# Start-up of the first SSD layer: pacing of the opening weight loads, order of the cumulative-sum matmuls among the first projections, and vector-engine weight splits

A Trainium2 kernel in raw Bass, reviewed for correctness before it was run.

## The reference

~~~python
import math
import jax, jax.numpy as jnp
from jax import lax
import numpy as np
D_MODEL = 1024
BATCH = 1
SEQ = 256
DEPTH = 4
N_MIXERS = 3
N_SSD = (DEPTH + 2) // 3
N_SC = (DEPTH + 1) // 3
N_NA = DEPTH // 3
SSD_EXPAND = 2
SSD_D_INNER = SSD_EXPAND * D_MODEL
SSD_HEAD_DIM = 64
SSD_HEADS = SSD_D_INNER // SSD_HEAD_DIM
SSD_GROUPS = 8
SSD_STATE = 128
SSD_CONV = 5
SSD_CHUNK = 128
SSD_CONV_DIM = SSD_D_INNER + 2 * SSD_GROUPS * SSD_STATE
SSD_IN_DIM = SSD_D_INNER + SSD_CONV_DIM + 2 * SSD_HEADS
DT_MIN = 1e-3
DT_MAX = 1e-1
SC_CONV = 3
GRID_W = 64
NA_HEADS = 16
NA_HEAD_DIM = D_MODEL // NA_HEADS
NA_WIN_ROWS = 8
NA_WIN_COLS = 16
NA_QCOL_BLOCK = 16
NA_KEY_COLS = NA_QCOL_BLOCK + NA_WIN_COLS
FFN_DIM = 4 * D_MODEL
EPS = 1e-5
kernel_name = 'hybrid_ssd_shortconv_natten_encoder'
def layer_norm(x, g, b):
    xf = x.astype(jnp.float32)
    mu = jnp.mean(xf, axis=-1, keepdims=True)
    var = jnp.mean(jnp.square(xf - mu), axis=-1, keepdims=True)
    y = (xf - mu) * lax.rsqrt(var + EPS)
    return y.astype(x.dtype) * g + b
def grouped_rmsnorm(y, w):
    shp = y.shape
    yg = y.reshape(shp[:-1] + (SSD_GROUPS, shp[-1] // SSD_GROUPS)).astype(jnp.float32)
    yg = yg * lax.rsqrt(jnp.mean(jnp.square(yg), axis=-1, keepdims=True) + EPS)
    return yg.reshape(shp).astype(y.dtype) * w
def depthwise_conv(x, w):
    k = w.shape[0]
    return lax.conv_general_dilated(
        x, w[:, None, :].astype(x.dtype), window_strides=(1,), padding=[(k // 2, k // 2)],
        dimension_numbers=('NWC', 'WIO', 'NWC'), feature_group_count=x.shape[-1])
def ssd_chunked(xs, dt, a_coef, bm, cm):
    seq = xs.shape[0]
    nc = seq // SSD_CHUNK
    hpg = SSD_HEADS // SSD_GROUPS
    xdt = (xs * dt[..., None]).reshape(nc, SSD_CHUNK, SSD_GROUPS, hpg, SSD_HEAD_DIM)
    a = (dt * a_coef).astype(jnp.float32).reshape(nc, SSD_CHUNK, SSD_GROUPS, hpg)
    a_cs = jnp.cumsum(a, axis=1)
    bc = bm.reshape(nc, SSD_CHUNK, SSD_GROUPS, SSD_STATE)
    cc = cm.reshape(nc, SSD_CHUNK, SSD_GROUPS, SSD_STATE)
    lower = jnp.tril(jnp.ones((SSD_CHUNK, SSD_CHUNK), dtype=bool))
    seg = a_cs[:, :, None] - a_cs[:, None, :]
    decay = jnp.exp(jnp.where(lower[None, :, :, None, None], seg, -jnp.inf))
    cb = jnp.einsum('clgn,csgn->clsg', cc, bc)
    y_diag = jnp.einsum('clsg,clsgk,csgkp->clgkp', cb, decay, xdt)
    decay_to_end = jnp.exp(a_cs[:, -1:] - a_cs)
    states = jnp.einsum('csgn,csgk,csgkp->cgkpn', bc, decay_to_end, xdt)
    chunk_decay = jnp.exp(a_cs[:, -1])
    def step(carry, inp):
        st, dec = inp
        return carry * dec[..., None, None] + st, carry
    init = jnp.zeros(states.shape[1:], states.dtype)
    _, prev = lax.scan(step, init, (states, chunk_decay))
    y_off = jnp.einsum('clgn,cgkpn,clgk->clgkp', cc, prev, jnp.exp(a_cs))
    return (y_diag + y_off).reshape(seq, SSD_HEADS, SSD_HEAD_DIM).astype(xs.dtype)
def run_ssd(xs, dt, a_coef, bm, cm):
    return lax.map(lambda t: ssd_chunked(t[0], t[1], a_coef, t[2], t[3]), (xs, dt, bm, cm))
def ssd_mixer(x, w_in, conv_w, conv_b, dt_bias, a_log, d_skip, norm_w, w_out):
    bsz, seq, _ = x.shape
    zxbcdt = x @ w_in
    z = zxbcdt[..., :SSD_D_INNER]
    xbc = zxbcdt[..., SSD_D_INNER:SSD_D_INNER + SSD_CONV_DIM]
    dt_raw = zxbcdt[..., SSD_D_INNER + SSD_CONV_DIM:]
    xbc = jax.nn.silu(depthwise_conv(xbc, conv_w) + conv_b)
    gn = SSD_GROUPS * SSD_STATE
    xs = xbc[..., :SSD_D_INNER].reshape(bsz, seq, SSD_HEADS, SSD_HEAD_DIM)
    bm = xbc[..., SSD_D_INNER:SSD_D_INNER + gn].reshape(bsz, seq, SSD_GROUPS, SSD_STATE)
    cm = xbc[..., SSD_D_INNER + gn:].reshape(bsz, seq, SSD_GROUPS, SSD_STATE)
    dt = jax.nn.softplus(dt_raw.reshape(bsz, seq, 2, SSD_HEADS) + dt_bias)
    a_coef = -jnp.exp(a_log)
    y_fwd = run_ssd(xs, dt[:, :, 0], a_coef[0], bm, cm)
    flip = lambda t: jnp.flip(t, axis=1)
    y_bwd = flip(run_ssd(flip(xs), flip(dt[:, :, 1]), a_coef[1], flip(bm), flip(cm)))
    y = y_fwd + y_bwd + d_skip[:, None] * xs
    y = y.reshape(bsz, seq, SSD_D_INNER) * jax.nn.silu(z)
    return grouped_rmsnorm(y, norm_w) @ w_out
def short_conv_mixer(x, w_in, conv_w, w_out):
    d = x.shape[-1]
    bch = x @ w_in
    b_gate, c_gate, h = bch[..., :d], bch[..., d:2 * d], bch[..., 2 * d:]
    return (b_gate * depthwise_conv(c_gate * h, conv_w)) @ w_out
def na_mixer(x, w_qkv, rpb, w_out):
    bsz, seq, d = x.shape
    rows = seq // GRID_W
    wr = min(NA_WIN_ROWS, rows)
    nqb = GRID_W // NA_QCOL_BLOCK
    qkv = (x @ w_qkv).reshape(bsz, rows, GRID_W, 3, NA_HEADS, NA_HEAD_DIM)
    q = qkv[:, :, :, 0] * (NA_HEAD_DIM ** -0.5)
    k = qkv[:, :, :, 1]
    v = qkv[:, :, :, 2]
    r = jnp.arange(rows)
    key_rows = jnp.clip(r - wr // 2, 0, rows - wr)[:, None] + jnp.arange(wr)
    qcol = (jnp.arange(nqb) * NA_QCOL_BLOCK)[:, None] + jnp.arange(NA_QCOL_BLOCK)
    key_cols = (jnp.clip(qcol[:, 0] - NA_WIN_COLS // 2, 0, GRID_W - NA_KEY_COLS)[:, None]
                + jnp.arange(NA_KEY_COLS))
    col_start = jnp.clip(qcol - NA_WIN_COLS // 2, 0, GRID_W - NA_WIN_COLS)
    in_win = ((key_cols[:, None, :] >= col_start[..., None])
              & (key_cols[:, None, :] < col_start[..., None] + NA_WIN_COLS))
    dr_idx = key_rows - r[:, None] + NA_WIN_ROWS - 1
    dc_idx = jnp.clip(key_cols[:, None, :] - qcol[:, :, None] + NA_WIN_COLS - 1,
                      0, 2 * NA_WIN_COLS - 2)
    bias = rpb[:, dr_idx[:, None, None, :, None], dc_idx[None, :, :, None, :]]
    bias = jnp.where(in_win[None, None, :, :, None, :], bias.astype(jnp.float32), -jnp.inf)
    def one(t):
        qs, ks, vs = t
        qb = qs.reshape(rows, nqb, NA_QCOL_BLOCK, NA_HEADS, NA_HEAD_DIM)
        kg = ks[key_rows[:, None, :, None], key_cols[None, :, None, :]]
        vg = vs[key_rows[:, None, :, None], key_cols[None, :, None, :]]
        s = jnp.einsum('rcqhd,rcikhd->hrcqik', qb, kg).astype(jnp.float32) + bias
        shp = s.shape
        p = jax.nn.softmax(s.reshape(shp[:4] + (shp[4] * shp[5],)), axis=-1).reshape(shp)
        o = jnp.einsum('hrcqik,rcikhd->rcqhd', p.astype(vs.dtype), vg)
        return o.reshape(rows * GRID_W, NA_HEADS * NA_HEAD_DIM)
    return lax.map(one, (q, k, v)) @ w_out
def sq_relu_mlp(x, w_in, w_out):
    return jnp.square(jax.nn.relu(x @ w_in)) @ w_out
def setup_inputs(seed: int = 0) -> dict:
    key = jax.random.key(seed)
    ks = jax.random.split(key, 24)
    f32 = jnp.float32
    beta = (8.0 * DEPTH) ** -0.25
    nrm = lambda k, shape, scale: jax.random.normal(k, shape, f32) * scale
    x = nrm(ks[0], (BATCH, SEQ, D_MODEL), 1.0)
    ln_mix_g = 1.0 + nrm(ks[1], (DEPTH, D_MODEL), 0.02)
    ln_mix_b = nrm(ks[2], (DEPTH, D_MODEL), 0.02)
    ln_ffn_g = 1.0 + nrm(ks[3], (DEPTH, D_MODEL), 0.02)
    ln_ffn_b = nrm(ks[4], (DEPTH, D_MODEL), 0.02)
    ffn_w_in = nrm(ks[5], (DEPTH, D_MODEL, FFN_DIM), D_MODEL ** -0.5)
    ffn_w_out = nrm(ks[6], (DEPTH, FFN_DIM, D_MODEL), beta * FFN_DIM ** -0.5)
    ssd_w_in = nrm(ks[7], (N_SSD, D_MODEL, SSD_IN_DIM), D_MODEL ** -0.5)
    ssd_conv_w = nrm(ks[8], (N_SSD, SSD_CONV, SSD_CONV_DIM), SSD_CONV ** -0.5)
    ssd_conv_b = nrm(ks[9], (N_SSD, SSD_CONV_DIM), 0.01)
    dt0 = jnp.exp(jax.random.uniform(ks[10], (N_SSD, 2, SSD_HEADS), f32,
                                     math.log(DT_MIN), math.log(DT_MAX)))
    ssd_dt_bias = dt0 + jnp.log(-jnp.expm1(-dt0))
    ssd_a_log = jnp.log(jax.random.uniform(ks[11], (N_SSD, 2, SSD_HEADS), f32, 1.0, 16.0))
    ssd_d = 1.0 + nrm(ks[12], (N_SSD, SSD_HEADS), 0.02)
    ssd_norm_w = 1.0 + nrm(ks[13], (N_SSD, SSD_D_INNER), 0.02)
    ssd_w_out = nrm(ks[14], (N_SSD, SSD_D_INNER, D_MODEL), beta * SSD_D_INNER ** -0.5)
    sc_w_in = nrm(ks[15], (N_SC, D_MODEL, 3 * D_MODEL), D_MODEL ** -0.5)
    sc_conv_w = nrm(ks[16], (N_SC, SC_CONV, D_MODEL), SC_CONV ** -0.5)
    sc_w_out = nrm(ks[17], (N_SC, D_MODEL, D_MODEL), beta * D_MODEL ** -0.5)
    na_w_qkv = nrm(ks[18], (N_NA, D_MODEL, 3 * D_MODEL), D_MODEL ** -0.5)
    na_rpb = nrm(ks[19], (N_NA, NA_HEADS, 2 * NA_WIN_ROWS - 1, 2 * NA_WIN_COLS - 1), 0.02)
    na_w_out = nrm(ks[20], (N_NA, D_MODEL, D_MODEL), beta * D_MODEL ** -0.5)
    return {'x': x, 'ln_mix_g': ln_mix_g, 'ln_mix_b': ln_mix_b, 'ln_ffn_g': ln_ffn_g,
            'ln_ffn_b': ln_ffn_b, 'ffn_w_in': ffn_w_in, 'ffn_w_out': ffn_w_out,
            'ssd_w_in': ssd_w_in, 'ssd_conv_w': ssd_conv_w, 'ssd_conv_b': ssd_conv_b,
            'ssd_dt_bias': ssd_dt_bias, 'ssd_a_log': ssd_a_log, 'ssd_d': ssd_d,
            'ssd_norm_w': ssd_norm_w, 'ssd_w_out': ssd_w_out,
            'sc_w_in': sc_w_in, 'sc_conv_w': sc_conv_w, 'sc_w_out': sc_w_out,
            'na_w_qkv': na_w_qkv, 'na_rpb': na_rpb, 'na_w_out': na_w_out}
def reference(x, ln_mix_g, ln_mix_b, ln_ffn_g, ln_ffn_b, ffn_w_in, ffn_w_out,
              ssd_w_in, ssd_conv_w, ssd_conv_b, ssd_dt_bias, ssd_a_log, ssd_d,
              ssd_norm_w, ssd_w_out, sc_w_in, sc_conv_w, sc_w_out,
              na_w_qkv, na_rpb, na_w_out):
    alpha = (2.0 * DEPTH) ** 0.25
    for i in range(DEPTH):
        kind = i % N_MIXERS
        j = i // N_MIXERS
        if kind == 0:
            h = ssd_mixer(x, ssd_w_in[j], ssd_conv_w[j], ssd_conv_b[j], ssd_dt_bias[j],
                          ssd_a_log[j], ssd_d[j], ssd_norm_w[j], ssd_w_out[j])
        elif kind == 1:
            h = short_conv_mixer(x, sc_w_in[j], sc_conv_w[j], sc_w_out[j])
        else:
            h = na_mixer(x, na_w_qkv[j], na_rpb[j], na_w_out[j])
        x = layer_norm(alpha * x + h, ln_mix_g[i], ln_mix_b[i])
        x = layer_norm(alpha * x + sq_relu_mlp(x, ffn_w_in[i], ffn_w_out[i]),
                       ln_ffn_g[i], ln_ffn_b[i])
    return x
_drawn_inputs = setup_inputs
def setup_inputs(seed=0):
    import zlib
    import numpy as np
    out = dict(_drawn_inputs(seed))
    spreads = {}
    factors = {'ssd_conv_b': 8.0, 'ssd_d': 8.0, 'ssd_norm_w': 7.947, 'na_rpb': 43.934}
    for name, (base, spread) in spreads.items():
        noise = np.random.default_rng([zlib.crc32(name.encode()), seed]).standard_normal(out[name].shape)
        drawn = base * np.exp(spread * noise) if base else spread * noise
        out[name] = __import__('jax').numpy.asarray(drawn.astype(out[name].dtype))
    for name, factor in factors.items():
        out[name] = (out[name] * factor).astype(out[name].dtype)
    return out
~~~

## The kernel before

This version passed the check below.

Parts that the change does not touch are left out, as marked.

~~~python
from contextlib import ExitStack
import concourse.bass as bass
from concourse import mybir
F32 = mybir.dt.float32
F32R = mybir.dt.float32r
ALU = mybir.AluOpType
ACT = mybir.ActivationFunctionType
AX = mybir.AxisListType
P = 128
D = 1024
SEQ = 256
NT = SEQ // P
KT = D // P
DEPTH = 4
ALPHA = (2.0 * DEPTH) ** 0.25
EPS = 1e-5
FFN = 4 * D
DI = 2 * D
HD = 64
HEADS = DI // HD
G = 8
NST = 128
HPG = HEADS // G
TAPS = 5
CONV_DIM = DI + 2 * G * NST
CT = CONV_DIM // P
GW = DI // G
SC_TAPS = 3
GRID_W = 64
ROWS = SEQ // GRID_W
NAH = 16
NAD = D // NAH
WIN_R, WIN_C = 8, 16
RPB_R, RPB_C = 2 * WIN_R - 1, 2 * WIN_C - 1
BLOCK_HEADS = 4
QCOLS = GRID_W // 2
KCOLS = 40
KEYS = ROWS * KCOLS
WINDOW = (ROWS - 1) * RPB_C + KCOLS
WINDOW_PAD = 136
WINDOW_BUFS = 3
UNIT = 2048
COLS = UNIT // KT
RAW = 3
SPLIT = 4
ACTS = 4
HEAD_UNITS = 3
MLP_LAG = 4
AHEAD_OF_NORM = {"ffn": (0, 1), "ssd": (2, 3), "conv": (1, 3), "attn": (2, 3)}
E_SIZE = 3072
E_SLOT = 2 * HPG * SEQ
TINY = 2.0e-38
GONE = -3.0e38
LAYERS = [("ssd", 0), ("conv", 0), ("attn", 0), ("ssd", 1)]
QKV_ORDER = ("vqk", "qkv")
# ... lines 56 to 108 left out
ATT_DENSE, ATT_TURN = attention_order()
# ... lines 110 to 116 left out
def build(nc, x, ln_mix_g, ln_mix_b, ln_ffn_g, ln_ffn_b, ffn_w_in, ffn_w_out, ssd_w_in, ssd_conv_w,
# ... lines 118 to 138 left out
    with ExitStack() as ctx:
        def sb(name, shape, dt=F32):
            return ctx.enter_context(nc.sbuf_tensor(name, shape, dt))
        def sem(name):
            return ctx.enter_context(nc.semaphore(name))
# ... lines 144 to 150 left out
        E = sb("E", [P, 2, E_SIZE])
# ... lines 152 to 172 left out
        dtt = xsT[:, :, :, :].rearrange("p a b c -> p (a b c)")[:, 0:8 * NT * 2 * HEADS].rearrange(
            "p (q t c) -> p q t c", q=8, t=NT)
        cs = sb("cumsum", [P, NT, 2 * HEADS])
        ncs = sb("neg_cumsum", [P, NT, 2 * HEADS])
        csT = sb("cumsum_rows", [2 * HEADS, SEQ])
        to_end = sb("decay_to_end", [P, NT, HEADS])
        from_end = sb("decay_from_end", [P, NT, HEADS])
# ... lines 180 to 186 left out
        rows_dram = nc.dram_tensor("cumsum_dram", [n_ssd, 2 * HEADS, SEQ], F32, kind="Internal").ap()
        Y = [[ctx.enter_context(nc.psum_tensor(f"y{t}{n}", [P, 512], F32)) for n in range(2)] for t in range(NT)]
        A = [ctx.enter_context(nc.psum_tensor(f"acc{n}", [P, 512], F32)) for n in range(2)]
        I = [ctx.enter_context(nc.psum_tensor(f"inner{n}", [P, 512], F32)) for n in range(2)]
        raw_landed = [sem(f"raw_landed{n}") for n in range(RAW)]
        x_landed = [sem(f"x_landed{t}") for t in range(NT)]
        par_landed = [sem(f"par_landed{n}") for n in range(2)]
# ... lines 194 to 236 left out
        w0 = NAH * 2 * KEYS
        windows = flat[:, w0:w0 + WINDOW_BUFS * 2 * WINDOW_PAD].rearrange("p (n z e) -> p n z e", n=WINDOW_BUFS, z=2)
        w0 += WINDOW_BUFS * 2 * WINDOW_PAD
        win_mask = flat[:, w0:w0 + 2 * KCOLS].rearrange("p (z e) -> p z e", z=2)
        score_b = [th[:, n, 0:2 * KEYS] for n in range(2)]
        prob_b = [xsT[:, n, :, :].rearrange("p a b -> p (a b)") for n in range(2)]
        probT_b = [conv[:, n, :, :].rearrange("p a b -> p (a b)") for n in range(2)]
        o_b = [gate[:, :], sq[:, :]]
        col0 = (GRID_W - KCOLS, 0)
        xs_end, xs_own = tri_a[:, 2, :], tri_b[:, 2, :]
        def decay_slot(n):
            return flat[:, (n % 2) * E_SLOT:(n % 2 + 1) * E_SLOT]
        e0 = 2 * E_SLOT
        cross = [flat[:, e0 + n * SEQ:e0 + (n + 1) * SEQ] for n in range(2)]
        e0 += 2 * SEQ
        y_off = flat[:, e0:e0 + 512]
        e0 += 512
        diag_out = flat[:, e0:e0 + P]
        def gate_of(m):
            return flat[:, (m - 1) % 2 * E_SLOT:(m - 1) % 2 * E_SLOT + 512] if m % G == G - 1 else gate[:, :]
        n_par_dmas = (6, (n_ssd - 1) * 6 + 1)
        out_units = [u for u, (kind, _, _) in enumerate(units) if kind in ("so", "co", "no", "fo")]
        in_units = [u for u in range(len(units)) if u not in out_units]
        extra = [names[("fi", HEAD_UNITS - 1) if kind == "ffn" else ("z", 1)] for kind, _, names in subs if kind in ("ffn", "ssd")]
        acc_of = {u: A[k % 2] for k, u in enumerate(u for u in in_units if u not in extra)}
        acc_of.update({u: Y[0][0] for u in extra})
        inner_of = {}
        last_unit = [max(names.values()) for _, _, names in subs]
        def ahead_of_norm(s, t):
            if t and s + 1 < len(subs) and subs[s + 1][0] in ("ssd", "conv"):
                return last_unit[s] + (3 if subs[s + 1][0] == "ssd" else 2)
            return last_unit[s] + AHEAD_OF_NORM[subs[s][0]][t]
        block = ctx.enter_context(nc.Block())
        def load_parameters(engine, j, landed):
            engine.dma_start(ssd_rows[:, j, 0:TAPS, :],
                             ssd_conv_w[j].rearrange("a (c p) -> c a p", p=P)).then_inc(landed, 16)
            engine.dma_start(ssd_rows[:, j, TAPS, :],
                             ssd_conv_b[j].rearrange("(c p) -> c p", p=P)).then_inc(landed, 16)
            engine.dma_start(ssd_rows[0:DI // P, j, TAPS + 1, :],
                             ssd_norm_w[j].rearrange("(c p) -> c p", p=P)).then_inc(landed, 16)
            engine.dma_start(dt_bias[:, j, :], ssd_dt_bias[j:j + 1].rearrange("a b c -> a (b c)")
                             .to_broadcast([P, 2 * HEADS])).then_inc(landed, 16)
            engine.dma_start(a_neg[:, j, :], ssd_a_log[j:j + 1].rearrange("a b c -> a (b c)")
                             .to_broadcast([P, 2 * HEADS])).then_inc(landed, 16)
            engine.dma_start(skip[:, j, :], ssd_d[j:j + 1].to_broadcast([P, HEADS])).then_inc(landed, 16)
        @block.sync
        def _(sp):
            sp.dma_start(xs[:, 0, :], x[0, 0:P, :]).then_inc(x_landed[0], 16)
            for u in range(len(units)):
                if u == 1:
                    sp.dma_start(xs[:, 1, :], x[0, P:2 * P, :]).then_inc(x_landed[1], 16)
                if u == RAW:
                    load_parameters(sp, 0, par_landed[0])
                parts, k, n = weight_parts(u)
                if u >= RAW:
                    sp.wait_ge(w_high_done, u - RAW + 1)
                    sp.wait_ge(w_low_done, u - RAW + 1)
                dst = raw[:, u % RAW, 0:k * n].rearrange("p (k n) -> p k n", k=k)
                if len(parts) == 1:
                    src = parts[0][0]
                    sp.dma_start(dst[:, 0:k // 2, :], src[:, 0:k // 2, :]).then_inc(raw_landed[u % RAW], 16)
                    sp.dma_start(dst[:, k // 2:k, :], src[:, k // 2:k, :]).then_inc(raw_landed[u % RAW], 16)
                else:
                    for src, c0, c1 in parts:
                        sp.dma_start(dst[:, :, c0:c1], src).then_inc(raw_landed[u % RAW], 16)
            last = len(subs) - 1
            for t in range(NT):
                sp.wait_ge(ln_out, 4 * last + 2 * t + 2)
                sp.dma_start(out[0, t * P:(t + 1) * P, :], xs[:, t, :]).then_inc(out_stored, 16)
            sp.wait_ge(out_stored, 16 * NT)
        @block.gpsimd
        def _(pool):
            step = [0]
            def own(ins):
                ins.then_inc(pool_step, 1)
                step[0] += 1
                pool.wait_ge(pool_step, step[0])
            own(nc.gpsimd.memset(ident[:, :], 0.0))
            own(nc.gpsimd.affine_select(out=ident[:, :], in_=ident[:, :], compare_op=ALU.not_equal, fill=1.0,
                                        base=0, pattern=[[-1, P]], channel_multiplier=1))
            nc.gpsimd.memset(half_neg[:, :], -0.5).then_inc(consts, 1)
            own(nc.gpsimd.memset(ones[:, :], 1.0))
            own(nc.gpsimd.affine_select(out=prefix[:, :], in_=ones[:, :], compare_op=ALU.is_ge, fill=0.0,
                                        base=0, pattern=[[1, P]], channel_multiplier=-1))
            own(nc.gpsimd.affine_select(out=suffix[:, :], in_=ones[:, :], compare_op=ALU.is_ge, fill=0.0,
                                        base=0, pattern=[[-1, P]], channel_multiplier=1))
            nc.gpsimd.memset(pad[:, :, :, :], 0.0).then_inc(consts, 1)
            pool.wait_ge(consts, 2)
            pool.wait_ge(x_landed[1], 16)
            for j in range(1, n_ssd):
                load_parameters(pool, j, par_landed[1])
            pool.dma_start(sc_rows[:, :, :], sc_conv_w[0].rearrange("a (c p) -> c a p", p=P)).then_inc(par_landed[1], 16)
            group = [0]
            head = [0]
            def load_gain_bias(s):
                g_src, b_src = (ln_ffn_g, ln_ffn_b) if s % 2 else (ln_mix_g, ln_mix_b)
                if s:
                    pool.wait_ge(ln_out, 4 * s)
                else:
                    pool.wait_ge(w_used, 2)
                pool.dma_start(gb[:, 0, :], g_src[s // 2:s // 2 + 1, :].to_broadcast([P, D])).then_inc(gb_landed, 16)
                pool.dma_start(gb[:, 1, :], b_src[s // 2:s // 2 + 1, :].to_broadcast([P, D])).then_inc(gb_landed, 16)
            def ln_power(s):
# ... lines 340 to 435 left out
        def _(pe):
            acc_count, inn_count = [0], [0]
            freed = {}
            n = dict.fromkeys(["conv", "z", "mlp", "op", "grp", "sc", "qkv", "dt", "opu"], 0)
            def take(bank, freed_by):
                if bank in freed:
                    pe.wait_ge(*freed[bank])
                freed[bank] = freed_by
            def acc_bank(freed_by):
                k = acc_count[0] % 2
                acc_count[0] += 1
                take(("a", k), freed_by)
                return A[k]
            def inner_bank(key, freed_by, ring=(("i", 0), ("i", 1))):
                kind, k = ring[inn_count[0] % len(ring)]
                inn_count[0] += 1
                take((kind, k), freed_by)
                inner_of[key] = {"i": I, "a": A, "y": [Y[t][c] for t in range(NT) for c in range(2)]}[kind][k]
                return inner_of[key]
# ... lines 455 to 458 left out
            def x_half(s, t, half):
                pe.wait_ge(xt_high, 4 * s + 2 * t + half + 1)
                pe.wait_ge(xt_low, 4 * s + 2 * t + half + 1)
            def features(u, bank, ts, arriving, cs=range(2)):
                wh, wl = weights(u)
                span = slice(ts[0] * P, (ts[-1] + 1) * P)
# ... lines 465 to 492 left out
            def dt_features(u):
                wh, wl = weights(u)
                bank = acc_bank((dt_copied, 1))
                n["dt"] += 1
                for k in range(KT):
                    col = k * 2 * HEADS
                    for part, (w, low) in enumerate(((wh, 0), (wh, 1), (wl, 0))):
                        mm = nc.tensor.matmul(bank[0:2 * HEADS, 0:SEQ], w[:, col:col + 2 * HEADS], xT[:, k, low, :],
                                              start=(k == 0 and part == 0), stop=(k == KT - 1 and part == 2))
                used(mm)
            def turn_dt():
                pe.wait_ge(dt_copied, 1)
# ... lines 505 to 508 left out
                mm.then_inc(dt_turned, 1)
            def used(mm):
                mm.then_inc(w_used, 1)
            FORM = {"bc": features, "x": features, "z": tokens, "dt": tokens, "fi": features, "cb": features,
                    "cc": features, "ch": features, "q": features, "k": features, "v": tokens}
            def freed_by(kind):
                if kind in ("bc", "x"):
                    n["conv"] += 1
# ... lines 517 to 533 left out
                return {"cc": sc_c, "ch": sc_prod, "cb": sc_gated}[kind], c
            def project(u, ts, bank=None, arriving=None):
                kind = units[u][0]
                if bank is None:
                    freed = freed_by(kind)
                    bank = Y[0][0] if u in extra else acc_bank(freed)
                in_tokens = {"fi": HEAD_UNITS, "cc": 1, "ch": 1}.get(kind, 0)
                form = tokens if units[u][2] < in_tokens else FORM[kind]
                if form is features:
                    mm = features(u, bank, ts, arriving)
                else:
                    mm = tokens(u, bank, ts, arriving, 2 * HEADS if kind == "dt" else COLS)
                if ts[-1] == NT - 1:
                    used(mm)
                return bank
            def project_half(u, part, banks):
                kind = units[u][0]
                if part == 0:
                    banks[u] = acc_bank(freed_by(kind))
                if FORM[kind] is tokens:
                    mm = tokens(u, banks[u], [part], None, COLS)
                else:
                    mm = features(u, banks[u], range(NT), None, [part])
                if part:
                    used(mm)
            def out_half(s, u, part, first):
                mm = out_part(s, u, n["opu"], first, False, [part])
# ... lines 561 to 577 left out
            def head_units(s, us):
                banks = {}
                for t in range(NT):
                    if t or not early_turn(s):
                        turn_x(s, t)
                    for i, u in enumerate(us):
                        banks[u] = project(u, [t], banks.get(u), arriving=(s, t) if i == 0 else None)
            def out_part(s, u, o, first, last, ts, ks=range(2), cs=range(2)):
                wh, wl = weights(u)
# ... lines 587 to 601 left out
                return mm
            def out_unit(s, u, first=False, between=None):
                o = n["opu"]
                n["opu"] += 1
# ... lines 606 to 610 left out
                else:
                    out_part(s, u, o, first, False, range(NT)).then_inc(w_used, 1)
            def tail(s, us, first=False, between=None):
                o = n["opu"]
                n["opu"] += len(us)
# ... lines 616 to 643 left out
            for s, (kind, j, names) in enumerate(subs):
                if kind == "ffn":
                    last = FFN // COLS - 1
                    head_units(s, [names[("fi", b)] for b in range(HEAD_UNITS)])
                    for b in range(HEAD_UNITS, last + 1):
                        project(names[("fi", b)], range(NT))
                        for q in {HEAD_UNITS: range(HEAD_UNITS - 1), HEAD_UNITS + 1: [HEAD_UNITS - 1]}.get(b, []):
                            o = n["op"] + q
# ... lines 652 to 663 left out
                elif kind == "ssd":
                    n0 = n["grp"]
                    n["grp"] += G
                    if s == 0:
                        for t in range(NT):
                            turn_x(s, t)
                        bank = None
                        for t in range(NT):
                            bank = project(names[("z", 0)], [t], bank, arriving=(s, t))
                        bank = None
                        for t in range(NT):
                            bank = project(names[("z", 1)], [t], bank)
                            turn_ssd_parameters(t)
                        dt_features(names[("dt", 0)])
# ... lines 678 to 681 left out
                    def cumsum():
# ... lines 683 to 685 left out
                        H = HEADS
# ... lines 687 to 690 left out
                        mm.then_inc(cs_acc, 1)
                    def cumsum_rows():
                        pe.wait_ge(cs_copied, n0 // G + 1)
                        bank = inner_bank(("cs_rows", j), (cs_rows, n0 // G + 1))
                        for t in range(NT):
                            mm = nc.tensor.transpose(bank[0:2 * HEADS, t * P:(t + 1) * P], cs[:, t, :], ident[:, :])
                        mm.then_inc(cs_turned, 1)
                    def turn_xs(g):
                        m = n0 + g
                        pe.wait_ge(silu_done, silu_count("x", m))
                        bank = inner_bank(("xs", m), (xs_copied, m + 1), ring=[("i", 1)])
                        for t in range(NT):
                            for c in range(2):
                                mm = nc.tensor.transpose(bank[:, t * GW + c * P:t * GW + (c + 1) * P],
                                                         xsT[:, m % 2, c, t * P:(t + 1) * P], ident[:, :])
                        mm.then_inc(xs_turned, 1)
                    def state_products(g, ring=(("i", 0),)):
                        m = n0 + g
                        pe.wait_ge(silu_done, silu_count("bc", m))
                        bank = inner_bank(("cb", m), (g_done, m + 1), ring)
                        bc = tri_a[:, m % 2, :]
                        for t in range(NT):
                            mm = nc.tensor.matmul(bank[:, t * SEQ:(t + 1) * SEQ], bc[:, t * P:(t + 1) * P],
                                                  bc[:, SEQ:2 * SEQ], start=True, stop=True)
                        mm.then_inc(cb_ready, 1)
                    def cross_chunk(g):
                        m = n0 + g
                        pe.wait_ge(cb_copied, m + 1)
                        pe.wait_ge(xs_scaled, m + 1)
                        bank = inner_bank(("off", m), (off_scaled, m + 1), ring=[("i", 1)])
                        for t in range(NT):
                            mm = nc.tensor.matmul(bank[:, t * GW:(t + 1) * GW], cross[m % 2][:, (1 - t) * P:(2 - t) * P],
                                                  xs_end[:, (1 - t) * GW:(2 - t) * GW], start=True, stop=True)
                        mm.then_inc(off_ready, 1)
                    def scan(g):
                        m = n0 + g
                        pe.wait_ge(g_done, m + 1)
                        pe.wait_ge(xs_copied, m + 1)
                        bank = inner_bank(("yg", m), (y_added, m + 1), ring=[("i", 0)])
                        for h in range(HPG):
                            for t in range(NT):
                                c = t * GW + h * HD
                                mm = nc.tensor.matmul(bank[:, c:c + HD], decay_slot(m)[:, h * SEQ + t * P:h * SEQ + (t + 1) * P],
                                                      tri_b[:, m % 2, c:c + HD], start=True, stop=True)
                        mm.then_inc(yg_ready, 1)
                    def turn_gated(g, ring=(("i", 1),)):
                        m, o = n0 + g, n["op"] + g
                        pe.wait_ge(scaled, m + 1)
                        bank = inner_bank(("op", o), (op_low, o + 1), ring)
                        for c in range(2):
                            for t in range(NT):
                                mm = nc.tensor.transpose(bank[:, c * SEQ + t * P:c * SEQ + (t + 1) * P],
                                                         gate_of(m)[:, t * GW + c * P:t * GW + (c + 1) * P], ident[:, :])
                        mm.then_inc(op_turned, 1)
                    bank = acc_bank(freed_by("bc"))
                    features(names[("bc", 0)], bank, range(NT), None, [0])
                    cumsum()
                    used(features(names[("bc", 0)], bank, range(NT), None, [1]))
                    cumsum_rows()
                    project(names[("x", 0)], range(NT))
                    project(names[("bc", 1)], range(NT))
                    state_products(0)
                    turn_xs(0)
                    project(names[("x", 1)], range(NT))
                    cross_chunk(0)
                    scan(0)
                    for i in range(2, G - 1):
                        project(names[("z", i)], range(NT))
                        if i == 2:
                            if s:
                                pe.wait_ge(y_free, 2 * s)
                            state_products(1, ring=[("y", 2)])
                        else:
                            state_products(i - 1)
                        turn_xs(i - 1)
                        project(names[("bc", i)], range(NT))
                        cross_chunk(i - 1)
                        scan(i - 1)
                        if i == 2:
                            turn_gated(0, ring=[("y", 3)])
                        project(names[("x", i)], range(NT))
                        if i == 2:
                            pe.wait_ge(silu_done, silu_count("z", n0 + 1))
                        out_unit(s, names[("so", i - 2)], first=(i == 2))
                        turn_gated(i - 1)
                    project(names[("bc", G - 1)], range(NT))
                    state_products(G - 2)
                    turn_xs(G - 2)
                    project(names[("x", G - 1)], range(NT))
                    cross_chunk(G - 2)
                    scan(G - 2)
                    bank = project(names[("z", G - 1)], [0])
                    state_products(G - 1, ring=[("a", acc_count[0] % 2)])
                    turn_xs(G - 1)
                    project(names[("z", G - 1)], [1], bank)
                    cross_chunk(G - 1)
                    scan(G - 1)
                    o = n["opu"]
                    n["opu"] += 1
                    out_part(s, names[("so", G - 3)], o, False, False, [0])
                    turn_gated(G - 2)
                    out_part(s, names[("so", G - 3)], o, False, False, [1]).then_inc(w_used, 1)
                    turn_gated(G - 1, ring=[("i", 0)])
                    tail(s, [names[("so", G - 2)], names[("so", G - 1)]])
                    n["op"] += G
                elif kind == "conv":
                    head_units(s, [names[("cc", 0)], names[("ch", 0)]])
                    for b in range(4):
                        if b:
                            project(names[("cc", b)], range(NT))
                            project(names[("ch", b)], range(NT))
                        project(names[("cb", b)], range(NT))
                        if b == 0:
                            pe.wait_ge(sc_tokens, 1)
# ... lines 805 to 813 left out
                else:
# ... lines 815 to 866 left out
                    for what in "qk":
                        project(names[(what, 0)], range(NT))
                    for h in range(NAH):
                        if h == 12:
# ... lines 871 to 899 left out
        def _(act):
            n = dict.fromkeys(["split", "step", "op", "turned", "grp", "conv", "th", "mlp"], 0)
            def split_to(last):
                while n["split"] <= min(last, len(units) - 1):
                    u = n["split"]
                    n["split"] += 1
                    _, k, c = weight_parts(u)
                    act.wait_ge(raw_landed[u % RAW], 32 * (u // RAW + 1))
                    if u >= SPLIT:
                        act.wait_ge(w_used, u - SPLIT + 1)
# ... lines 910 to 1245 left out
        def _(dve):
            n = dict.fromkeys(["split", "step", "op", "turned", "grp", "conv", "th", "mlp"], 0)
            V = nc.vector
# ... lines 1249 to 1256 left out
            def split_to(last):
                while n["split"] <= min(last, len(units) - 1):
                    u = n["split"]
                    n["split"] += 1
                    _, k, c = weight_parts(u)
                    dve.wait_ge(raw_landed[u % RAW], 32 * (u // RAW + 1))
                    c0 = 0
                    if u == 0:
# ... lines 1265 to 1287 left out
            def norm(s, t):
# ... lines 1289 to 1303 left out
                chain(V.bn_aggr(mv[:, :], stats[:, :, :]))
                V.tensor_scalar(small[:, t:t + 1], mv[:, 1:2], EPS, None, ALU.add).then_inc(var_done, 1)
                dve.wait_ge(gb_landed, 32 * (s + 1))
                cents = []
# ... lines 1308 to 1317 left out
            for s, (kind, j, names) in enumerate(subs):
# ... lines 1319 to 1351 left out
                elif kind == "ssd":
# ... lines 1353 to 1355 left out
                    def time_constants():
# ... lines 1357 to 1365 left out
                        v, w1, e, r, r2, a = (dtt[:, q, :, :] for q in range(6))
                        chain(V.tensor_scalar(w1, e, 2.0, None, ALU.add))
                        chain(V.reciprocal(w1, w1))
                        chain(V.tensor_tensor(r, e, w1, ALU.mult))
                        chain(V.tensor_tensor(r2, r, r, ALU.mult))
                        chain(V.tensor_scalar(e, r2, 1.0 / 15, None, ALU.mult))
                        for q in (13, 11, 9, 7, 5, 3):
                            chain(V.scalar_tensor_tensor(out=e, in0=e, scalar=1.0 / q, in1=r2, op0=ALU.add, op1=ALU.mult))
                        chain(V.scalar_tensor_tensor(out=e, in0=e, scalar=1.0, in1=r, op0=ALU.add, op1=ALU.mult))
                        chain(V.tensor_scalar(w1, v, 0.0, None, ALU.max))
                        chain(V.scalar_tensor_tensor(out=dts[:, :, :], in0=e, scalar=2.0, in1=w1, op0=ALU.mult, op1=ALU.add))
                        V.tensor_scalar(dtt[:, 7, :, :], dts[:, :, :], TINY, None, ALU.max).then_inc(dt_floor, 1)
                        V.scalar_tensor_tensor(out=a, in0=dts[:, :, :], scalar=-1.0,
                                               in1=spread(a_neg[:, j, :], [[0, NT], [1, cols]]),
# ... lines 1380 to 1450 left out
                    def add_cross(g):
                        scale_cross(g)
                        add_own(g)
                    def rms_known(g):
                        dve.wait_ge(rms_done, n0 + g + 1)
                    def gate_scan(g):
                        m = n0 + g
                        if 0 < g < G - 1:
                            dve.wait_ge(op_turned, n["turned"] + 1)
                            n["turned"] += 1
                        dve.wait_ge(off_added, m + 1)
                        dve.wait_ge(yg_ready, m + 1)
                        V.tensor_tensor(gate_of(m), y_off, inner_of[("yg", m)][:, :], ALU.add).then_inc(y_added, 1)
                        dve.wait_ge(y_added, m + 1)
                        V.scalar_tensor_tensor(out=gate_of(m), in0=gate_of(m), scalar=0.5, in1=tri_c[:, m % 3, :],
                                               op0=ALU.mult, op1=ALU.mult).then_inc(gated, 1)
                    def silu_z(g):
                        m = n0 + g
                        bank = finished(names[("z", g)])
                        if m >= 3:
                            dve.wait_ge(gated, m - 2)
                        silu(tri_c[:, m % 3, :], bank[:, :])
                    def silu_bc(g, y):
                        m = n0 + g
                        if m >= 2:
                            dve.wait_ge(cb_ready, m - 1)
                        silu(tri_a[:, m % 2, :], y)
                    def silu_x(g, y):
                        m = n0 + g
                        if m >= 2:
                            dve.wait_ge(xs_turned, m - 1)
                        silu(xsT[:, m % 2, :, :].rearrange("p a b -> p (a b)"), y)
                    if s == 0:
                        split_to(2)
                        silu_z(0)
                        split_to(3)
                        for q in range(n_ssd):
                            dve.wait_ge(par_turned, q + 1)
                            bank = inner_of[("par", q)]
                            V.tensor_scalar(ssd_par[:, q, 0:TAPS + 1, :], bank[:, 0:(TAPS + 1) * CT]
                                            .rearrange("p (a b) -> p a b", b=CT), 0.5, None, ALU.mult).then_inc(par_done, 1)
                            V.tensor_copy(ssd_par[:, q, TAPS + 1, 0:DI // P],
                                          bank[:, (TAPS + 1) * CT:(TAPS + 1) * CT + DI // P]).then_inc(par_done, 1)
                        dve.wait_ge(par_turned, n_ssd + 1)
                        V.tensor_copy(sc_par[:, :, :], inner_of[("par", n_ssd)][:, 0:SC_TAPS * KT]
                                      .rearrange("p (a b) -> p a b", b=KT)).then_inc(par_done, 1)
                        dve.wait_ge(par_done, 2 * n_ssd + 1)
                        dve.wait_ge(a_done, 1)
                    first = min(names[("dt", 0)], names[("z", 0)])
                    split_to(first + 3)
                    time_constants()
                    split_to(first + 5)
                    dve.wait_ge(cs_acc, mixer + 1)
                    sums = inner_of[("cs", j)]
                    V.tensor_copy(cs[:, :, :], sums[:, 0:NT * 2 * HEADS].rearrange("p (t c) -> p t c", t=NT)).then_inc(cs_copied, 1)
                    dve.wait_ge(dt_log, mixer + 1)
                    chain(V.tensor_tensor(ncs[:, :, :], dtt[:, 6, :, :], sums[:, 0:NT * 2 * HEADS]
                                          .rearrange("p (t c) -> p t c", t=NT), ALU.subtract))
                    chain(V.tensor_tensor(apart[:, :, :], ncs[:, :, HEADS:2 * HEADS], ncs[:, :, 0:HEADS], ALU.subtract))
                    V.tensor_tensor(to_end[:, :, :], spread(ncs[:, 0, 0:1], [[3 * HEADS, NT], [1, HEADS]]),
                                    sums[:, NT * 2 * HEADS:NT * 3 * HEADS].rearrange("p (t c) -> p t c", t=NT),
                                    ALU.add).then_inc(ncs_done, 1)
                    if s:
                        silu_z(0)
                    silu_z(1)
                    dve.wait_ge(cs_turned, mixer + 1)
                    V.tensor_copy(csT[:, :], inner_of[("cs_rows", j)][0:2 * HEADS, 0:SEQ]).then_inc(cs_rows, 1)
                    y = taps("bc", 0)
                    split_to(first + 6)
                    silu_bc(0, y)
                    y = taps("x", 0)
                    dve.wait_ge(ends_done, mixer + 1)
                    silu_x(0, y)
                    join_decays(0)
                    y = taps("bc", 1)
                    decayed_products(0)
                    split_to(first + 7)
                    silu_bc(1, y)
                    y = taps("x", 1)
                    scale_cross(0)
                    silu_x(1, y)
                    split_to(first + 8)
                    join_decays(1)
                    add_own(0)
                    gate_scan(0)
                    for i in range(2, G - 1):
                        silu_z(i)
                        decayed_products(i - 1)
                        if i == 2:
                            split_to(first + 10)
                            scale_cross(1)
                            gated_low(0)
                            add_own(1)
                            gate_scan(1)
                            split_to(first + 11)
                            y = taps("bc", 2)
                            rms_known(1)
                            split_to(names[("bc", 2)] + 4)
                            silu_bc(2, y)
                            gated_low(1)
                            silu_x(2, taps("x", 2))
                            join_decays(2)
                        else:
                            split_to(names[("z", i)] + 4)
                            join_decays(i)
                            add_cross(i - 1)
                            y = taps("bc", i)
                            gate_scan(i - 1)
                            silu_bc(i, y)
                            rms_known(i - 1)
                            split_to(names[("bc", i)] + 4)
                            silu_x(i, taps("x", i))
                            gated_low(i - 1)
                        split_to(names[("x", i)] + 4)
                        if 2 < i < G - 2:
                            split_to(names[("so", i - 2)] + 4)
                    decayed_products(G - 2)
                    y = taps("bc", G - 1)
                    join_decays(G - 1)
                    scale_cross(G - 2)
                    silu_bc(G - 1, y)
                    y = taps("x", G - 1)
                    add_own(G - 2)
                    silu_x(G - 1, y)
                    gate_scan(G - 2)
# ... lines 1576 to 1588 left out
                elif kind == "conv":
                    for b in range(4):
# ... lines 1591 to 1607 left out
                        for q in range(SC_TAPS):
                            for i in range(2):
# ... lines 1610 to 1615 left out
                                else:
                                    done[i] = step(V.tensor_scalar(y, src, w, None, ALU.mult))
                        bank = result(names[("cb", b)])
                        after(done[1])
# ... lines 1620 to 1623 left out
                else:
                    def biased(h):
# ... lines 1626 to 1635 left out
                        chain(V.tensor_reduce(st[:, 0:2], views(sc), AX.X, ALU.max))
                        V.tensor_scalar(st[:, 2:4], st[:, 0:2], -1.0, None, ALU.mult).then_inc(s_max, 1)
                    def sum_inverse(h):
                        st = att[:, h % 4, :]
# ... lines 1640 to 1665 left out
_INS = ["x", "ln_mix_g", "ln_mix_b", "ln_ffn_g", "ln_ffn_b", "ffn_w_in", "ffn_w_out", "ssd_w_in", "ssd_conv_w",
        "ssd_conv_b", "ssd_dt_bias", "ssd_a_log", "ssd_d", "ssd_norm_w", "ssd_w_out", "sc_w_in", "sc_conv_w",
        "sc_w_out", "na_w_qkv", "na_rpb", "na_w_out"]
def kernel(**inputs):
# ... lines 1670 to 1674 left out
    for name in _INS:
        a = np.ascontiguousarray(inputs[name])
        arrays[f"in_{name}"] = a
        args.append(nc.dram_tensor(f"in_{name}", a.shape, mybir.dt.from_np(a.dtype), kind="ExternalInput").ap())
    args.append(nc.dram_tensor("out_x", (1, SEQ, D), F32, kind="ExternalOutput").ap())
# ... lines 1680 to 1683 left out
~~~

## The change

The change shortens the critical path at the start of the first SSD mixer. The sync queue holds back weight unit 1 until part of unit 0 has landed, so that the first projection's weights do not share the DMA engines with later loads. On the tensor engine the cumulative sum moves behind the whole of `bc` 0, and its row transposes move between the two halves of `x` 0, so that projection work covers the vector engine's latency. On the vector engine, the low splits of units 5 and 6 come later for `s == 0`, so that the cumulative-sum copies and the first silus start sooner.

~~~diff
--- before.py
+++ after.py
@@ -284,8 +284,9 @@
             sp.dma_start(xs[:, 0, :], x[0, 0:P, :]).then_inc(x_landed[0], 16)
             for u in range(len(units)):
                 if u == 1:
                     sp.dma_start(xs[:, 1, :], x[0, P:2 * P, :]).then_inc(x_landed[1], 16)
+                    sp.wait_ge(raw_landed[0], 16)
                 if u == RAW:
                     load_parameters(sp, 0, par_landed[0])
                 parts, k, n = weight_parts(u)
                 if u >= RAW:
@@ -743,12 +744,20 @@
                                                          gate_of(m)[:, t * GW + c * P:t * GW + (c + 1) * P], ident[:, :])
                         mm.then_inc(op_turned, 1)
                     bank = acc_bank(freed_by("bc"))
                     features(names[("bc", 0)], bank, range(NT), None, [0])
-                    cumsum()
+                    if s:
+                        cumsum()
                     used(features(names[("bc", 0)], bank, range(NT), None, [1]))
-                    cumsum_rows()
-                    project(names[("x", 0)], range(NT))
+                    if s:
+                        cumsum_rows()
+                        project(names[("x", 0)], range(NT))
+                    else:
+                        cumsum()
+                        bank = acc_bank(freed_by("x"))
+                        features(names[("x", 0)], bank, range(NT), None, [0])
+                        cumsum_rows()
+                        used(features(names[("x", 0)], bank, range(NT), None, [1]))
                     project(names[("bc", 1)], range(NT))
                     state_products(0)
                     turn_xs(0)
                     project(names[("x", 1)], range(NT))
@@ -1498,9 +1507,9 @@
                         dve.wait_ge(a_done, 1)
                     first = min(names[("dt", 0)], names[("z", 0)])
                     split_to(first + 3)
                     time_constants()
-                    split_to(first + 5)
+                    split_to(first + (5 if s else 4))
                     dve.wait_ge(cs_acc, mixer + 1)
                     sums = inner_of[("cs", j)]
                     V.tensor_copy(cs[:, :, :], sums[:, 0:NT * 2 * HEADS].rearrange("p (t c) -> p t c", t=NT)).then_inc(cs_copied, 1)
                     dve.wait_ge(dt_log, mixer + 1)
@@ -1515,13 +1524,14 @@
                     silu_z(1)
                     dve.wait_ge(cs_turned, mixer + 1)
                     V.tensor_copy(csT[:, :], inner_of[("cs_rows", j)][0:2 * HEADS, 0:SEQ]).then_inc(cs_rows, 1)
                     y = taps("bc", 0)
-                    split_to(first + 6)
+                    split_to(first + (6 if s else 5))
                     silu_bc(0, y)
                     y = taps("x", 0)
                     dve.wait_ge(ends_done, mixer + 1)
                     silu_x(0, y)
+                    split_to(first + 6)
                     join_decays(0)
                     y = taps("bc", 1)
                     decayed_products(0)
                     split_to(first + 7)
~~~

## The check

The check is the build for the chip, then a run in the instruction-level simulator with its race detector on. The run must end, and the outputs must be finite and agree with the reference within bounds. The ways it can end:

A. it passes
B. a data race: two accesses to the same memory (SBUF, PSUM or DRAM) that nothing orders, a PSUM bank conflict among them
C. a semaphore race: a wait that different increments can meet, or an increment or clear that is not ordered with a wait and can change what the wait sees
D. deadlock or hang: instructions wait on each other for ever, whether the build finds the cycle, the simulator stops, or the run times out
E. NaN or inf turns up in an output or on the way
F. wrong values: finite, but they differ from the reference by more than the check allows
G. a read of memory that was never written or still holds another tile's data, or an access out of bounds
H. the build refuses the kernel: no space, an operand or instruction that the hardware rules do not allow, or a check of the builder such as low-precision accumulation
I. the chip stops the program with an error

## The review, before the run

**Sync queue (least trusted).** For u = 0, SP issues two DMAs on `raw_landed[0]`. If `len(parts) == 1` they are the halves `dst[:, 0:k // 2, :]` and `dst[:, k // 2:k, :]`; otherwise they are two column parts. The existing wait `32 * (u // RAW + 1)` confirms a total of 32 per unit. Each DMA carries `.then_inc(raw_landed[u % RAW], 16)`.

At u = 1 the new line is `sp.wait_ge(raw_landed[0], 16)`. Both DMAs are in flight and nothing orders one against the other. Sixteen can come from the first DMA, from the second, or from a mixture such as 9 + 7.

The Trainium skill ("DMA: Bandwidth & Descriptors") says that completion is not FIFO per issuing engine, and that two DMAs in flight on one semaphore can meet a wait meant for the first. The wait therefore does not identify any one half.

No data is read on its strength: SP only goes on to load unit 1 into raw slot 1. ACT and DVE still wait for the full 32 before reading slot 0. So there is no data race and no wrong value, but the wait itself is ambiguous.

The other DMA waits shown take the total of everything in flight: 32 per unit on `raw_landed`, `32 * (s + 1)` on `gb_landed`, and `16 * NT` on `out_stored`. The two x tiles have separate semaphores. This is the only partial DMA wait in the shown code. A detector that treats the two completions as unordered reports it; one that treats a queue as FIFO lets it through. The wait cannot hang, since 32 always arrives.

**PE order, s = 0.** The visible order points to units z0 = 0, z1 = 1, dt = 2, bc0 = 3, x0 = 4, bc1 = 5, x1 = 6.
- Accumulator banks: z0 takes A0, z1 takes Y[0][0], dt takes A1, bc0 takes A0 and x0 takes A1. `acc_bank` is called in the same order as before, so `acc_of` still agrees.
- The earlier x0 write to A1 is guarded by `take`, through dt's entry `(dt_copied, 1)`. Losing the incidental order through `cs_copied` costs nothing.
- `inner_bank` is still called for `cs`, then `cs_rows`, then the group banks, so ring parity holds.
- Splitting x0 with `[0]` and `[1]` uses the same call form as bc0. `used` fires once, on the second half, so `w_used` still counts one per unit.
- For `s != 0` the sequence is unchanged.

**DVE splits against waits.** Splitting unit u needs `w_used >= u - 3`.
- `split_to(4)` needs 1 and precedes `cs_acc`. PE can then run bc0, cumsum and x0 half 0.
- `cumsum_rows` waits for `cs_copied`, which DVE signals before it waits for `cs_turned`. There is no cycle.
- `split_to(5)` needs 2 and comes after `taps("bc", 0)`, which needs only bc0. PE's bc1 follows x0, so it is only delayed.
- `split_to(6)` needs 3 and comes before `join_decays(0)`. The steps in between need x0 and `ends_done`, not x1.
- For s = 6, the repeated `split_to(first + 6)` does nothing.

**Raw slots.** Loading unit 7 needs low split 4, and unit 8 needs low split 5; both are reached. ACT's split order is hidden. One possible cycle would be ACT deferring high split 4 until after work that depends on `cumsum_rows`. That is unlikely, because in the old order DVE's `split_to(first + 5)`, which needs ACT's high splits up to unit 5, came before `cs_copied`, for which `cumsum_rows` waits.

**Aliases.** `dtt` covers the whole of `xsT`: 8·2·64 = 1024 floats per partition. `silu_x(0)` overwrites planes 0 to 3, and `silu_x(1)` planes 4 to 7. DVE has already passed `cs_acc` and used plane 6 for `ncs`, so the later cumsum is still ordered ahead of the overwrite.

**Numerics and shapes.** The operands, the accumulation groups and their contents are the same, so no value should change. No new allocation or instruction form appears.

Chances: A 0.34, B 0.03, C 0.54, D 0.05, E 0.005, F 0.015, G 0.01, H 0.005, I 0.005.

Forecast: C.

## The result

The version failed with a semaphore race.

~~~text
SemaphoreRace: SP (I-57) waits for semaphore $100 raw_landed0 >= 16, which can be met by SP (I-53) (incremented it to 16) and also by SP (I-54) (incremented it to 32): on hardware the wait may pass after either.
~~~

## The repair

A later version passed the same check. Against the failing version:

~~~diff
--- before.py
+++ after.py
@@ -279,19 +279,19 @@
             engine.dma_start(a_neg[:, j, :], ssd_a_log[j:j + 1].rearrange("a b c -> a (b c)")
                              .to_broadcast([P, 2 * HEADS])).then_inc(landed, 16)
             engine.dma_start(skip[:, j, :], ssd_d[j:j + 1].to_broadcast([P, HEADS])).then_inc(landed, 16)
         @block.sync
         def _(sp):
             sp.dma_start(xs[:, 0, :], x[0, 0:P, :]).then_inc(x_landed[0], 16)
             for u in range(len(units)):
                 if u == 1:
                     sp.dma_start(xs[:, 1, :], x[0, P:2 * P, :]).then_inc(x_landed[1], 16)
-                    sp.wait_ge(raw_landed[0], 16)
+                    sp.wait_ge(x_landed[0], 16)
                 if u == RAW:
                     load_parameters(sp, 0, par_landed[0])
                 parts, k, n = weight_parts(u)
                 if u >= RAW:
                     sp.wait_ge(w_high_done, u - RAW + 1)
                     sp.wait_ge(w_low_done, u - RAW + 1)
                 dst = raw[:, u % RAW, 0:k * n].rearrange("p (k n) -> p k n", k=k)
                 if len(parts) == 1:
                     src = parts[0][0]
~~~

## Why

**The fault.** The failing line is the one added to the sync block at u = 1: `sp.wait_ge(raw_landed[0], 16)`. Two DMAs ahead of it increment that semaphore.

In the trip u = 0, SP issues the load of weight unit 0 as two transfers. They are either the two halves `dst[:, 0:k // 2, :]` and `dst[:, k // 2:k, :]`, or the loop over two column parts. Each ends in `.then_inc(raw_landed[u % RAW], 16)`, and with `RAW = 3` that is `raw_landed[0]`. Units 1 and 2 use the other two semaphores, and unit 3 is issued after the wait in SP's own order. The only increments that can meet the wait are therefore the two of unit 0, which are the I-53 and I-54 of the message.

**How the message comes about.** SP does not wait between the two transfers. The checker's record has I-53 raising the semaphore to 16 and I-54 raising it to 32, and both values satisfy `>= 16`. Nothing fixes which transfer lands first, so the wait names no particular event: "on hardware the wait may pass after either".

The Trainium skill ("DMA: Bandwidth & Descriptors") goes further. Each participating DMA engine posts its own +1, so sixteen may even be a mixture of the two transfers.

**Why the older waits on this semaphore are sound.** ACT and DVE wait for `32 * (u // RAW + 1)`, the total of both transfers. Unit u + RAW is not issued until `w_high_done` and `w_low_done` show that slot's previous contents split. A total can only be met when everything in flight has landed. The new wait asked for half of a total.

**The repair.** One line differs: the wait becomes `sp.wait_ge(x_landed[0], 16)`. In the sync block `x_landed[0]` is incremented once, by `sp.dma_start(xs[:, 0, :], x[0, 0:P, :])`, and the other x tile has `x_landed[1]`. Sixteen is then the full count of a single DMA, so only one event can meet the wait. This cures the ambiguity and does not merely silence the report.

It also changes the pacing. SP now holds unit 1 until the first x tile has landed, and no longer until part of unit 0 has. What that does to the start-up time is not shown.

**What has nothing to do with it.** The repaired version keeps the tensor-engine reordering (`cumsum()` and `cumsum_rows()` moved for `s == 0`, `x` 0 in two halves). It also keeps the three vector-engine changes: `split_to(first + (5 if s else 4))`, `split_to(first + (6 if s else 5))` and the added `split_to(first + 6)`. It passed the same check, so these lines neither cause the race nor break anything the check tests.

**Other cures (not run).** Waiting for 32 on `raw_landed[0]` would also be unambiguous by the same count, at the cost of holding unit 1 for the whole of unit 0. Giving the first half of unit 0 its own semaphore would keep the intended pacing point, but the ACT and DVE waits, which count 32 per unit on `raw_landed[0]`, would have to change with it or they would never be met.

**Not settled.** The lines that fix unit 0's part count are left out, so whether its transfers are row halves or column parts is open. The fault is the same either way. The failing version was not shown running past the report.

## On a chip

Probably no wrong values: the wait could pass after either transfer or a mixture of both, but it only delays SP's next loads, while the shown splits on ACT and DVE still wait for the full 32 before using the slot. The harm would be pacing that varies from run to run. This rests on the code and on the skill page about DMA completion order; no chip run is shown.

## The review in hindsight

The review named the right line and the right letter. The deciding step was to count the increments behind the new wait: two DMAs of 16 each on `raw_landed[0]`, "Both DMAs are in flight and nothing orders one against the other", against a threshold of 16. It then set this beside the other DMA waits shown, all of which ask for a total.

It also kept two questions apart. It found that "No data is read on its strength", which closed B and F, and did not take that as a reason for the wait to be acceptable. Its closing of the PE and DVE hunks is borne out, since the repaired version keeps them all and passes.

The open point that the review names in favour of A is whether the detector takes one queue's DMAs as completing in order. The tool message settles that: the order in which SP issued the two transfers did not make the wait acceptable.

## What to carry to other kernels

When a change adds a wait on a DMA semaphore, list every transfer that may have been issued on that semaphore by that point, those already landed included, and reject a threshold that counts only part of the increments of transfers that nothing orders against each other. A partial count of such transfers, such as 16 of 32, does not say which of them landed, even when one queue issued both. A wait that only paces later loads is held to the same rule, so give it the full total, or a semaphore with a single transfer in flight.
